# A change to a kernel

A Trainium2 kernel in Tile. Each change is traced through the code before it is run; then its result is given, and at the end why.

## The inputs

From the reference program:

~~~python
D_MODEL = 1024
BATCH = 1
SEQ = 512
DEPTH = 2
ATT_HEADS = 8
ATT_KV_HEADS = 2
HEAD_DIM = 64
IDX_HEADS = 8
IDX_DIM = 64
TOPK_MAX = 256
Q_BLOCK = 128
ROPE_THETA = 10000.0
RWKV_HEADS = 4
RWKV_HEAD = 64
RWKV_DECAY_LORA = 32
RWKV_A_LORA = 32
RWKV_MV_LORA = 32
RWKV_GATE_LORA = 64
RWKV_GN_EPS = 64e-5
GDN_HEADS = 4
GDN_HEAD = 64
GDN_CONV = 4
GDN_CHUNK = 64
D_FF = 2816
NORM_EPS = 1e-6
ATT_W = ATT_HEADS * HEAD_DIM
KV_W = ATT_KV_HEADS * HEAD_DIM
RWKV_W = RWKV_HEADS * RWKV_HEAD
GDN_W = GDN_HEADS * GDN_HEAD
MIX_W = ATT_W + RWKV_W + GDN_W
ATT_SPLITS = (ATT_W, KV_W, KV_W, IDX_HEADS * IDX_DIM, IDX_DIM, IDX_HEADS)
RWKV_SPLITS = (RWKV_W, RWKV_W, RWKV_W, RWKV_DECAY_LORA, RWKV_A_LORA, RWKV_GATE_LORA)
GDN_SPLITS = (GDN_W, GDN_W, GDN_W, GDN_W, GDN_HEADS, GDN_HEADS)
RWKV_IN = sum(RWKV_SPLITS)
GROUP_SPLITS = (sum(ATT_SPLITS), RWKV_IN, sum(GDN_SPLITS))
IN_W = sum(GROUP_SPLITS)
GRID_W = 64
CTX_LEN = 256
N_EVEN = (DEPTH + 1) // 2
N_ODD = DEPTH // 2
def setup_inputs(seed=0):
    out = dict(first_inputs(seed))
    for name, value in second_inputs(seed + 1).items():
        if name != "x":
            out[name + "_2"] = value
    return out
def setup_inputs(seed=0):
    import zlib
    import numpy as np
    out = dict(_drawn_inputs(seed))
    spreads = {}
    factors = {'att_q_norm': 8.0,
     'att_k_norm': 8.0,
     'rwkv_a0': 3.08,
     'rwkv_gn_w': 5.625,
     'rwkv_gn_b': 5.206,
     'rwkv_v0': 8.0,
     'rwkv_v_down': 7.233,
     'rwkv_v_up': 7.099,
     'gdn_o_norm': 4.679,
     'ctx_2': 6.401,
     'ada_b_2': 2.751,
     'norm1_g_2': 2.783,
     'norm2_g_2': 4.311,
     'q_norm_g_2': 8.0,
     'kv_norm_g_2': 8.0,
     'q_gain_2': 8.0,
     'k_gain_2': 8.0}
    for name, (base, spread) in spreads.items():
        noise = np.random.default_rng([zlib.crc32(name.encode()), seed]).standard_normal(out[name].shape)
        drawn = base * np.exp(spread * noise) if base else spread * noise
        out[name] = __import__('jax').numpy.asarray(drawn.astype(out[name].dtype))
    for name, factor in factors.items():
        out[name] = (out[name] * factor).astype(out[name].dtype)
    return out
~~~

## The kernel

This version passes the check below. Parts that the changes do not touch are left out, as marked.

~~~python
from contextlib import ExitStack, contextmanager
import math
import numpy as np
import concourse.bass as bass
import concourse.tile as tile
from concourse import mybir
from concourse._compat import with_exitstack
F32 = mybir.dt.float32
F32R = mybir.dt.float32r
I32 = mybir.dt.int32
BF16 = mybir.dt.bfloat16
AF = mybir.ActivationFunctionType
ALU = mybir.AluOpType
AX = mybir.AxisListType
D = 1024
T = 512
F = 2816
KD = D // 128
NF = F // 128
SL = 1024
EPS = 1e-6
# ... lines 22 to 28 stand in the diff
    same = (i[:, None] // 64) == (i[None, :] // 64)
    le = (i[:, None] <= i[None, :])
# ... lines 31 to 33 left out
    pos = np.arange(T, dtype=f)
# ... lines 35 to 62 left out
_PO = {}
# ... lines 64 to 78 left out
class Net:
    def __init__(self, ctx, tc, cst):
        self.ctx, self.tc, self.nc = ctx, tc, tc.nc
        nc = self.nc
        self.xp = ctx.enter_context(tc.tile_pool(name="xp", bufs=1))
        self.sm = ctx.enter_context(tc.tile_pool(name="sm", bufs=2))
        self.fp = ctx.enter_context(tc.tile_pool(name="fp", bufs=1))
        self.wraw = ctx.enter_context(tc.tile_pool(name="wraw", bufs=3))
        self.whi = ctx.enter_context(tc.tile_pool(name="whi", bufs=2))
        self.wlo = ctx.enter_context(tc.tile_pool(name="wlo", bufs=2))
        self.ps = ctx.enter_context(tc.tile_pool(name="ps", bufs=1, space=bass.MemoryType.PSUM))
        self.dr = ctx.enter_context(tc.tile_pool(name="dr", bufs=1, space=bass.MemoryType.DRAM))
        self.cst = self.xp.tile([128, _CN], F32, name="cst")
        self.reset = self.xp.tile([128, T], BF16, name="reset")
# ... lines 93 to 98 stand in the diff
    def phase(self):
        self.base += 400000
        self.next = {}
        self.tc.cur_priority = self.base
    @contextmanager
    def stream(self, tag, level):
        old, pri = self.tag, self.tc.cur_priority
        key = (tag, level)
        self.tag, self.tc.cur_priority = tag, self.next.get(key, self.base + int(level * 40000))
        yield
        self.next[key] = self.tc.cur_priority
        self.tag, self.tc.cur_priority = old, pri
    def c(self, name):
        o, n = _CO[name]
# ... lines 113 to 121 stand in the diff
    def slab(self, src, k, n):
        nc = self.nc
        raw = self.wraw.tile([128, SL], F32, tag="wraw", name="wraw")
        hi = self.whi.tile([128, SL], F32R, tag="whi", name="whi")
        lo = self.wlo.tile([128, SL], F32R, tag="wlo", name="wlo")
        nc.sync.dma_start(out=raw[:, :k * n].rearrange("p (k n) -> p k n", k=k), in_=src)
        nc.scalar.copy(out=hi[:, :k * n], in_=raw[:, :k * n])
# ... lines 129 to 136 left out
    def split(self, src, hi, lo):
        self.nc.scalar.copy(out=hi, in_=src)
        self.nc.vector.tensor_sub(out=lo, in0=src, in1=hi.bitcast(F32))
# ... lines 140 to 145 left out
        for _ in range(3):
# ... lines 147 to 150 left out
    def split_x(self, x, g):
        nc = self.nc
        hi, lo = [], []
# ... lines 154 to 171 left out
            nc.tensor.matmul(b[:, t * 128:(t + 1) * 128], lhsT=bc(rc[:, t:t + 1], [128, 128]), rhs=self.c("ident"),
                             start=(t == 0), stop=(t == nt - 1))
# ... lines 174 to 176 left out
    def sumsq(self, xs, w=T):
# ... lines 178 to 186 left out
    def split_mod(self, x, G, sh, w=T, tag="xs"):
        nc = self.nc
        _, r = self.rms(self.sumsq(x, w), "od", w // 128, EPS)
        per = T // w
        hi, lo = [], []
# ... lines 192 to 202 left out
    def ffn(self, x, xs, wg, wu, wd, scale):
        nc = self.nc
        xh, xl, r = xs
        hh, hl = [], []
        for f0 in range(0, NF, 2):
            tags = ("pj", "pj", "c", "c") if f0 % 4 == 0 else ("a", "a", "x", "x")
            pb = [[self.bank("pg", tags[2 * i + j]) for j in range(2)] for i in range(2)]
# ... lines 210 to 216 left out
            for i in range(2):
                t1, t2 = self.f("t1"), self.f("t2")
                if r is not None:
                    nc.vector.tensor_mul(out=t1, in0=pb[i][0], in1=r)
                    nc.scalar.activation(out=t1, in_=t1, func=AF.Silu)
                    nc.vector.tensor_mul(out=t2, in0=pb[i][1], in1=r)
                    nc.vector.tensor_mul(out=t2, in0=t1, in1=t2)
                else:
# ... lines 225 to 232 stand in the diff
        nc = self.nc
        nk = len(order)
        for half in range(2):
            pb = [self.bank(f"pd{d}", t) for d, t in enumerate(("a", "a", "x", "x") if (half == 0) == (first == "a") else ("pj", "pj", "c", "c"))]
            for i0 in range(0, nk, 2):
                f0 = order[i0]
                wh, wl = self.slab(w[f0 * 128:(f0 + 2) * 128, half * 512:(half + 1) * 512]
# ... lines 240 to 248 left out
class Mix:
    def __init__(self, net, l, x, par, w_in, lup, v_down, v_up, w_out, vfirst, fill=lambda: None):
# ... lines 251 to 253 left out
        self.sm = net.sm
        (self.xh, self.xl, self.r), self.rc = net.split_x(x, self.p("mix_norm"))
        xd = n.dr.tile([128, KD, T], F32, name=f"xd{l}")
        for k in range(KD):
            nc.sync.dma_start(out=xd[:, k], in_=x[k])
        self.lp = net.xp.tile([128, 256], F32, tag="lp", name="lp")
        nc.scalar.dma_start(out=self.lp, in_=lup)
        if l:
            self.v_down, self.v_up = v_down, v_up
# ... lines 263 to 268 stand in the diff
            self.kr.append(self.rwkv_kr(0))
        with chain("x", 1):
            self.index_in()
        with chain("a"):
            self.kr.append(self.rwkv_kr(1))
# ... lines 274 to 304 stand in the diff
            for i in (4, 5, 6, 7):
                self.yh[i], self.yl[i] = n.f("yh", F32R), n.f("yl", F32R)
                n.split(self.y[i], self.yh[i], self.yl[i])
        x[:] = [n.f("x", tag="x") for _ in range(KD)]
        with n.stream("w", 5):
            for k in range(KD):
                nc.sync.dma_start(out=x[k], in_=xd[:, k])
# ... lines 312 to 315 left out
    def proj_fm(self, c0, n=128):
        with self.n.stream("w", 2):
# ... lines 318 to 321 left out
            P = self.n.f("pz")
            self.nc.vector.tensor_mul(out=P[:n], in0=b[:n], in1=self.r[:n])
        return P
    def proj_tm(self, c0, evac, tiles=range(4)):
        with self.n.stream("w", 2):
            bs = [self.n.bank("pt") for _ in range(2)]
            for kh in range(2):
                wh, wl = self.n.slab(self.w_in[kh * 512:(kh + 1) * 512, c0:c0 + 256].rearrange("(k p) n -> p k n", p=128), 4, 256)
                for j, t in enumerate(tiles):
                    o = bs[j // 2][:, (j % 2) * 256:(j % 2 + 1) * 256]
                    for k in range(4):
                        kk = kh * 4 + k
                        ts = slice(t * 128, (t + 1) * 128)
# ... lines 335 to 343 left out
        self.nc.tensor.transpose(out, in_, self.n.c("ident")[:in_.shape[0], :in_.shape[0]])
# ... lines 345 to 351 left out
        nc.scalar.copy(out=self.xt, in_=b[:, :320].rearrange("p (t c) -> p t c", t=4))
    def rope_tables(self, g):
# ... lines 354 to 360 left out
        for h in range(2):
            o, s = slice(h * 32, h * 32 + 32), slice(32 - h * 32, 64 - h * 32)
            nc.gpsimd.tensor_mul(out=b[:, :, o], in0=sd[:, :, o], in1=bc(g3[:, :, s], [128, 4, 32]))
        return a, b
# ... lines 365 to 371 stand in the diff
            nc.vector.tensor_mul(out=u3[:, :, o], in0=x3[:, :, s], in1=w(b[:, o]))
        nc.gpsimd.tensor_mul(out=out, in0=x3, in1=w(a))
        nc.vector.tensor_add(out=out, in0=out, in1=u3)
    def stack_q(self, x):
# ... lines 376 to 380 left out
        for e in range(2):
            q = self.n.f("qs", F32R)
            src = b[e * 64:(e + 1) * 64]
# ... lines 384 to 387 left out
    def proj_q(self, c0, tiles=range(4)):
# ... lines 389 to 393 left out
    def index_in(self):
        nc, n = self.nc, self.n
        sm = self.sm
# ... lines 397 to 437 left out
    def att_in(self):
        nc, n, sm = self.nc, self.n, self.sm
        kk, sq = n.f("kk"), n.f("ksq")
        self.v = n.f("v").rearrange("p (t c) -> p t c", t=4)
        def evac(t, b):
            nc.scalar.activation(out=kk[:, t * 128:(t + 1) * 128], in_=b[:, 0:128], func=AF.Copy, scale=self.rc[:, t:t + 1])
            nc.scalar.activation(out=self.v[:, t], in_=b[:, 128:256], func=AF.Copy, scale=self.rc[:, t:t + 1])
        self.proj_tm(592, evac)
        yield
        nc.scalar.activation(out=sq, in_=kk, func=AF.Square, scale=0.125)
        kss = n.s([128, 8], "kss", 1)
        nc.vector.tensor_reduce(out=kss, in_=sq.rearrange("p (h c) -> p h c", c=64), axis=AX.X, op=ALU.add)
        krs = n.rsqrt(kss, 8, EPS)
        ka, kb = self.rope_tables(self.p("k_norm"))
        b = [n.bank("kT") for _ in range(2)]
        for t in range(4):
            kr = n.f("kr")[:, :256].rearrange("p (g a c) -> p g a c", g=2, a=2)
            self.rope(kk[:, t * 128:(t + 1) * 128], ka[:, t], kb[:, t], 2, kr[:, :, 0, :])
            s = bc(krs[:, 2 * t:2 * t + 2].rearrange("p (g o) -> p g o", o=1), [128, 2, 64])
            nc.vector.tensor_mul(out=kr[:, :, 1, :], in0=kr[:, :, 0, :], in1=s)
            nc.gpsimd.tensor_copy(out=kr[:, :, 0, :], in_=kr[:, :, 1, :])
            for g in range(2):
                self.tr(b[g][:, t * 128:(t + 1) * 128], kr[:, g].rearrange("p a c -> p (a c)"))
        self.kh = [n.f(f"kh{g}", F32R) for g in range(2)]
        self.kl = [n.f(f"kl{g}", F32R) for g in range(2)]
        for g in range(2):
            n.split(b[g], self.kh[g], self.kl[g])
        self.qab = self.rope_tables(self.p("q_norm"))
        self.q = self.proj_q(848)
        qss = n.s([128, 32], "qss", 1)
        for t in range(4):
            sq = n.f("qsq")
            nc.scalar.activation(out=sq, in_=self.q[t], func=AF.Square, scale=0.125)
            nc.vector.tensor_reduce(out=qss[:, t * 8:(t + 1) * 8], in_=sq.rearrange("p (h c) -> p h c", c=64), axis=AX.X, op=ALU.add)
# ... lines 472 to 493 stand in the diff
                                               op0=ALU.add, op1=ALU.max, accum_out=mx[:, h:h + 1])
                c = slice(t * 8 + h, t * 8 + h + 1)
                hs = slice(h, h + 1)
                nc.vector.scalar_tensor_tensor(out=nb[:, hs], in0=mx[:, hs], scalar=-1.0, in1=qsc[:, c], op0=ALU.mult, op1=ALU.mult)
# ... lines 498 to 518 stand in the diff
        nc, n, sm = self.nc, self.n, self.sm
        n.uid += 1
        s1 = n.dr.tile([64, 2064], F32, name=f"s1_{n.uid}")
        s2 = n.dr.tile([2, 64, 256], F32, name=f"s2_{n.uid}")
# ... lines 523 to 526 left out
        for th in range(2):
# ... lines 528 to 538 left out
                                 in1=bc(X[:, s:s + 1, 0:m], [64, a, m]))
            nc.vector.tensor_add(out=X[:, s + 1:, 0:m], in0=X[:, s + 1:, 0:m], in1=tt)
# ... lines 541 to 555 stand in the diff
                L = G[th][e][:, :, 0:128]
                nc.vector.tensor_mul(out=L, in0=L, in1=w2(n.c("off16")))
# ... lines 558 to 563 left out
                fin(th, b.rearrange("p (i c) -> p i c", i=4))
        ST = self.half("ST")
# ... lines 566 to 574 stand in the diff
        else:
            prod(XT0, v, lambda h, b: nc.vector.tensor_mul(
# ... lines 577 to 579 left out
        es = lambda e: slice(e * 64, e * 64 + 64)
        tok = lambda th, u: slice(th * 256 + u * 128, th * 256 + u * 128 + 128)
        bR = n.bank("bR")
        for th, u, e in blocks:
# ... lines 584 to 589 left out
        for th in range(2):
            nc.gpsimd.memset(M[th], 0.0)
            nc.gpsimd.memset(B[th], 0.0)
        for cp in range(2):
# ... lines 594 to 605 left out
            for th in range(2):
                for e in range(2):
                    v = lambda a: a[es(e), cp::2, es(e)]
                    src = lambda a: b[es(e), a * 256 + th * 128:a * 256 + (th + 1) * 128].rearrange("p (u k) -> p u k", u=2)
# ... lines 610 to 613 left out
        for th, u, e in blocks:
# ... lines 615 to 633 left out
        self.nc.scalar.copy(out=w.rearrange("p (i c) -> p i c", i=8), in_=bc(y.rearrange("p (i o) -> p i o", o=1), [128, 8, 64]))
# ... lines 635 to 643 left out
    def shifted(self, c0, j, out):
        nc = self.nc
        P = self.proj_fm(c0)
        nc.scalar.activation(out=out, in_=P, func=AF.Copy, scale=self.omu[:, j:j + 1])
        nc.vector.scalar_tensor_tensor(out=out[:, 1:T], in0=P[:, 0:T - 1], scalar=self.p("mu", j), in1=out[:, 1:T],
                                       op0=ALU.mult, op1=ALU.add)
        return out
    def rwkv_in(self):
        nc, n = self.nc, self.n
        c0 = self.c0r = 1360
# ... lines 654 to 660 stand in the diff
        self.vs = [self.shifted(c0 + 512 + hp * 128, 4 + hp, n.f(f"v{hp}", tag="ca"[hp])) for hp in range(2)]
# ... lines 662 to 687 left out
    def rwkv(self, hp):
# ... lines 689 to 702 stand in the diff
        sq = n.f("sq")
        nc.scalar.activation(out=sq, in_=k, func=AF.Square, scale=self.p("k_k", hp))
# ... lines 705 to 707 left out
        nc.vector.scalar_tensor_tensor(out=kkn, in0=k, scalar=self.p("k_k", hp), in1=b, op0=ALU.mult, op1=ALU.mult)
# ... lines 709 to 721 left out
        AR = [n.f("AR").rearrange("p (u a c) -> p u a c", u=2, a=2) for _ in range(2)]
        hv = lambda x, th: x[:, th * 256:(th + 1) * 256].rearrange("p (u c) -> p u c", u=2)
        for th in range(2):
            nc.vector.scalar_tensor_tensor(out=AR[th][:, :, 0, :], in0=hv(kkn, th), scalar=-1.0, in1=hv(e1, th), op0=ALU.mult, op1=ALU.mult)
            nc.vector.tensor_mul(out=AR[th][:, :, 1, :], in0=hv(r, th), in1=hv(e3, th))
        be, ka = n.f("be"), n.f("ka")
# ... lines 728 to 736 left out
        R = self.half("R")
# ... lines 738 to 740 left out
        b8 = b.rearrange("p (i c) -> p i c", i=8)
        for th in range(2):
            nc.scalar.copy(out=R[th][:, :, 0:64], in_=b8[:, th * 4:th * 4 + 4])
        BH, KH, V = [n.f(nm).rearrange("p (i c) -> p i c", i=8) for nm in ("BH", "KH", "V")]
        nc.scalar.copy(out=BH, in_=self.to_tm(bh))
        nc.scalar.copy(out=KH, in_=self.to_tm(kh))
# ... lines 747 to 777 stand in the diff
        bY = yield from self.core(GB, R, BH, RT, pc, (KH, V))
        y0, y = n.f("y0"), n.f("y")
        nc.vector.tensor_add(out=y0, in0=bY, in1=YE)
        b = n.bank("cen")
        nc.tensor.matmul(b, lhsT=n.c("cen"), rhs=y0, start=True, stop=True)
        nc.scalar.copy(out=y, in_=b)
        sq = n.f("sq")
        nc.scalar.activation(out=sq, in_=y, func=AF.Square)
        rs = n.rsqrt(self.compact(sq, "sel64"), 8, 64e-5)
# ... lines 787 to 794 stand in the diff
        o, t = self.n.f(name), self.n.f("cv")
        nc.scalar.activation(out=t, in_=P, func=AF.Copy, scale=self.p("conv", 18 + j))
        for i in range(3):
            d = 3 - i
            nc.vector.scalar_tensor_tensor(out=t[:, d:T], in0=P[:, 0:T - d], scalar=self.p("conv", i * 6 + j), in1=t[:, d:T],
                                           op0=ALU.mult, op1=ALU.add)
# ... lines 801 to 803 left out
    def gdn_in(self):
        nc, n, sm = self.nc, self.n, self.sm
# ... lines 806 to 828 left out
    def gdn(self, hp):
        nc, n, sm, c0, g, eg = self.nc, self.n, self.sm, self.c0g, self.gg, self.eg
        hs = slice(2 * hp, 2 * hp + 2)
# ... lines 832 to 839 left out
        for src in (k, q):
# ... lines 841 to 854 left out
        for j, (src, sc) in enumerate(((k, rk), (q, rq))):
# ... lines 856 to 860 left out
        R = self.half("R")
        KH = n.f("KH").rearrange("p (i c) -> p i c", i=8)
# ... lines 863 to 865 left out
        for th in range(2):
            nc.vector.tensor_mul(out=R[th][:, :, 0:64], in0=b[:, th * 4:th * 4 + 4], in1=w8(kgs[:, th * 4:th * 4 + 4]))
        b = self.to_tm(v)
        for th in range(2):
# ... lines 870 to 872 left out
        for th in range(2):
# ... lines 874 to 878 left out
            for e in range(2):
# ... lines 880 to 888 left out
                es = slice(e * 64, e * 64 + 64)
# ... lines 890 to 895 left out
        nc.scalar.copy(out=w.rearrange("p (t e c) -> p t e c", t=4, e=2),
                              in_=bc(g[:, :, hs].rearrange("p t (e o) -> p t e o", o=1), [128, 4, 2, 64]))
# ... lines 898 to 902 left out
        bY = yield from self.core(GA, R, KH, qg, pc, beta=self.beta[:, :, hs].rearrange("p t (e o) -> p t e o", o=1))
        y = n.f("y")
        nc.scalar.copy(out=y, in_=bY)
        sq = n.f("sq")
# ... lines 907 to 913 stand in the diff
        self.n, self.tc, self.nc, self.par = net, net.tc, net.nc, par
        self.sm = net.sm
        self.tr = lambda out, in_: self.nc.tensor.transpose(out, in_, net.c("ident")[:in_.shape[0], :in_.shape[0]])
# ... lines 917 to 919 left out
    def ada(self, w, l):
# ... lines 921 to 931 left out
                raw = [n.wraw.tile([128, SL], F32, tag="wraw", name="wraw") for _ in range(2)]
# ... lines 933 to 947 left out
        G = n.xp.tile([128, 3, 8], F32, name=f"G{l}")
        for i, (c, j, nm) in enumerate(((0, 1, "norm1_g"), (0, 4, "norm2_g"), (1, 1, "norm1_g"))):
# ... lines 950 to 954 left out
    def proj(self, w, c0, m, hi, lo, width=T):
# ... lines 956 to 961 left out
    def gained(self, xs, g, w):
        nc, n = self.nc, self.n
        hs, ls = [], []
# ... lines 965 to 973 left out
    def latent_kv(self, w_in, hi, lo, w, pe):
# ... lines 975 to 982 left out
        nc.scalar.copy(out=t[:32, :w], in_=b[:32, :w])
# ... lines 984 to 986 left out
        nc.scalar.copy(out=pe, in_=b[:, 0:w // 4].rearrange("p (t c) -> p t c", c=32))
        rc, _ = n.rms(n.sumsq(ckv, w), "okv", w // 128, EPS)
# ... lines 989 to 995 stand in the diff
        cw = self.p("conv_w")
        nc.scalar.activation(out=t, in_=P, func=AF.Copy, scale=cw[:, 4 + j:5 + j])
        for i, to, fr in ((0, slice(1, T), slice(0, T - 1)), (2, slice(0, T - 1), slice(1, T))):
            nc.vector.scalar_tensor_tensor(out=t[:, to], in0=P[:, fr], scalar=cw[:, i * 4 + j:i * 4 + j + 1], in1=t[:, to],
                                           op0=ALU.mult, op1=ALU.add)
        nc.vector.tensor_mul(out=t, in0=t, in1=gate)
        return t
    def rope32(self, dst, src, t, nh):
# ... lines 1004 to 1009 left out
        for a in range(2):
            for b in range(2):
                nc.vector.tensor_mul(out=u[:, :, a, b], in0=s5[:, :, a, 1 - b], in1=bc(sn[:, :, a, b], [128, nh, 8]))
        nc.vector.tensor_mul(out=dst, in0=src, in1=bc(cos2[:, t:t + 1], [128, nh, 32]))
        nc.vector.tensor_add(out=dst, in0=dst, in1=u.rearrange("p h a b c -> p h (a b c)"))
# ... lines 1015 to 1020 stand in the diff
        with n.stream("c", 0):
            ct = [n.f("ctx") for _ in range(4)]
            for k in range(4):
                nc.sync.dma_start(out=ct[k].rearrange("p (k c) -> p k c", k=2), in_=ctx[:, 2 * k:2 * k + 2])
# ... lines 1025 to 1030 stand in the diff
            cq = [n.f("cq") for _ in range(3)]
            for j in range(3):
                nc.scalar.copy(out=cq[j], in_=self.proj(w_in, j * 128, 128, hh, hl))
            qrc, _ = n.rms(n.sumsq(cq), "oq", 4, EPS)
            qh, ql = self.gained(cq, self.p("q_norm_g"), T)
            lat[0], krc[0] = self.latent_kv(w_in, hh, hl, T, pe[:, 0:4])
        with n.stream("w", 3):
            ys.append(conv(0))
        with n.stream("c", 0):
# ... lines 1040 to 1045 left out
            for hp in range(4):
                wh, wl = n.slab(w_uq[:, hp * 192:(hp + 1) * 192].rearrange("(k p) n -> p k n", p=128), 3, 192)
                for th in range(2):
                    b = n.bank("q96")
                    for tt in range(2):
                        ts = slice((2 * th + tt) * 128, (2 * th + tt + 1) * 128)
# ... lines 1052 to 1071 left out
            nc.vector.tensor_scalar(out=qsc, in0=n.rsqrt(qss, 32, EPS), scalar1=96 ** -0.5, scalar2=None, op0=ALU.mult)
            pess = n.s([128, 6], "pess", 1)
            sq = n.f("pesq")[:, :192].rearrange("p (t c) -> p t c", t=6)
            nc.scalar.activation(out=sq, in_=pe, func=AF.Square, scale=96 ** -0.5)
            nc.vector.tensor_reduce(out=pess, in_=sq, axis=AX.X, op=ALU.add)
            nc.vector.tensor_mul(out=pe, in0=pe, in1=bc(kg[:, 64:96].rearrange("p (o c) -> p o c", o=1), [128, 6, 32]))
# ... lines 1078 to 1084 stand in the diff
                for t in range(6):
                    (lh, ll), ts = lat[t // 4], slice((t % 4) * 128, (t % 4 + 1) * 128)
                    b = n.bank("kv")
                    for k in range(2):
                        nc.tensor.matmul(b, lhsT=lh[k][:, ts], rhs=wh[:, k], start=(k == 0), stop=False)
                        nc.tensor.matmul(b, lhsT=lh[k][:, ts], rhs=wl[:, k], start=False, stop=False)
                        nc.tensor.matmul(b, lhsT=ll[k][:, ts], rhs=wh[:, k], start=False, stop=(k == 1))
                    b3 = b.rearrange("p (h a c) -> p h a c", h=4, a=2)
                    for a, d in enumerate((kn, V)):
                        nc.scalar.activation(out=d[t][:, half * 4:half * 4 + 4], in_=b3[:, :, a], func=AF.Copy,
                                             scale=krc[t // 4][:, t % 4:t % 4 + 1])
# ... lines 1096 to 1105 left out
        yh, yl = [None] * 8, [None] * 8
# ... lines 1107 to 1110 left out
        def keys(hp):
            Qs, Ks = [], []
            for e in range(2):
                b = n.bank("qT", "x")
                for t in range(4):
                    self.tr(b[:96, t * 128:(t + 1) * 128], q[hp][t // 2][:, t % 2, e])
                Qs.append((n.f("Qh", F32R)[:96], n.f("Ql", F32R)[:96]))
                n.split(b[:96], *Qs[e])
            k2 = []
            for th in range(3):
                k2.append(n.f("k2", tag="c")[:, 0:384].rearrange("p (t h c) -> p t h c", t=2, h=2))
                for tt in range(2):
                    t = 2 * th + tt
                    rs = krs[:, t, 2 * hp:2 * hp + 2].rearrange("p (h o) -> p h o", o=1)
                    nc.vector.tensor_mul(out=k2[th][:, tt, :, 0:64], in0=kn[t][:, 2 * hp:2 * hp + 2], in1=bc(rs, [128, 2, 64]))
                    nc.gpsimd.tensor_mul(out=k2[th][:, tt, :, 64:96], in0=bc(per[:, t:t + 1], [128, 2, 32]), in1=bc(rs, [128, 2, 32]))
            for e in range(2):
                b = n.bank("kT", "x")
                for t in range(4):
                    self.tr(b[:96, t * 128:(t + 1) * 128], k2[t // 2][:, t % 2, e])
                Ks.append((n.f("Kh", F32R)[:96], n.f("Kl", F32R)[:96]))
                n.split(b[:96], *Ks[e])
            b = n.bank("kT", "x")
            for e in range(2):
                for t in range(2):
                    self.tr(b[:96, (2 * e + t) * 128:(2 * e + t + 1) * 128], k2[2][:, t, e])
            Kc = (n.f("Kh", F32R)[:96], n.f("Kl", F32R)[:96])
            n.split(b[:96], *Kc)
            return Qs, [[Ks[e], tuple(k[:, e * 256:(e + 1) * 256] for k in Kc)] for e in range(2)]
        def attend(hp, Qs, Ks, t):
            ts = slice(t * 128, (t + 1) * 128)
            pT = [[None] * 2 for _ in range(2)]
            for e in range(2):
# ... lines 1144 to 1156 left out
                nc.vector.scalar_tensor_tensor(out=m[:, 3:4], in0=m[:, 2:3], scalar=-1.0, in1=c, op0=ALU.mult, op1=ALU.mult)
                ps = []
                for s, w in enumerate((T, 256)):
                    p = n.f("p2", tag="w")
                    nc.scalar.activation(out=p[:, :w], in_=bs[s][:, :w], func=AF.Exp, bias=m[:, 3:4], scale=c, accum_out=se[:, s:s + 1])
# ... lines 1162 to 1168 stand in the diff
                    for i in range(w // 128):
                        nc.tensor.matmul(b[:, i * 128:(i + 1) * 128], lhsT=ps[s][:, i * 128:(i + 1) * 128], rhs=dg,
                                         start=(i == 0), stop=(i == w // 128 - 1))
                    pT[e][s] = n.f("pT2", tag="c")
                    (nc.scalar.copy if s else nc.vector.tensor_copy)(out=pT[e][s][:, :w], in_=b[:, :w])
# ... lines 1174 to 1178 left out
            n.split(o[:, 0:128], yh[hp][:, ts], yl[hp][:, ts])
        with n.stream("a", 1):
            sets = [keys(0)]
            for hp in range(4):
                yh[hp], yl[hp] = n.f("yh", F32R, "xs"), n.f("yl", F32R, "xs")
# ... lines 1184 to 1191 stand in the diff
        hh, hl, _ = n.split_mod(x, self.G[1][:, 0], self.mv(1, 0))
        dh, dl = n.slab(cd.rearrange("(k p) n -> p k n", p=128), 2, 512)
        A = []
        for g in range(4):
            for t in range(4):
                ts = slice(t * 128, (t + 1) * 128)
                b = n.bank("f1", "pcaca"[len(A) % 5] + ("j" if len(A) % 5 == 0 else ""))
                for k in range(2):
# ... lines 1200 to 1206 stand in the diff
        Fh, Fl = [None] * 8, [None] * 8
        for half in range(2):
            banks = [n.bank("f2", tg) for tg in (("pj", "pj", "c", "c") if half == 0 else ("a", "a", "x", "x"))]
# ... lines 1210 to 1231 left out
def kernel_body(ctx: ExitStack, tc: tile.TileContext, a: dict, out: bass.AP):
# ... lines 1233 to 1246 left out
    for l in range(2):
        par = pars[l]
        P = lambda nm: par[:, _PO[nm][0]:_PO[nm][0] + 8]
# ... lines 1250 to 1275 left out
        for nm in ("w0", "a0", "k_k", "k_a", "r_k", "gn_w", "gn_b"):
            d[nm] = fm(i[f"rwkv_{nm}"][l])
        par.append(np.concatenate([d[k] for k, _ in _PF], 1))
    A, R = 1352, 1352 + 896
# ... lines 1280 to 1314 left out
~~~

## The check

Each version is built for the chip and then run in the instruction-level simulator with its race detector on. The run must end, and the outputs must be finite and agree with the reference within bounds. A version can fail by a data race, a semaphore race, a deadlock, NaN or inf, wrong values, a read of memory that it has not written, or a refusal by the build. The simulator fills memory that was never written with NaN and refuses most reads of bytes that still belong to an earlier tile. Tile gives a tile its slot at its first write; tiles of one tag take their slots in the order in which the code first writes them, while other ready work may be reordered; a deadlock over slots is found when the kernel is built. The race detector takes semaphore waits and drains, with what follows from them, as order. Queue order serves between TensorE's matmuls and transposes, except in the row-tile case below; on another engine it does not order a compute instruction's write after an earlier compute instruction's read, whatever the distance. It also counts as data races, when nothing orders them, two engines on one PSUM bank and 32-partition quadrant, reads included; two matmuls from different row tiles of one tiling mode into one bank and quadrant; and two Pool instructions in which different Q7 cores both read or both write the same 16 partitions, the cores being counted from each operand's start partition. A wait on an engine's compute instruction covers its earlier compute instructions. Most reads of SBUF or PSUM bytes last written under another tensor's name are refused, padding included.

## Change 1, to the kernel above

~~~diff
--- before.py
+++ after.py
@@ -22,7 +22,7 @@
 DEC = math.exp(-0.5)
 BIG = 1e30
 SEL = -3e38
-NXS, NC, NA, NW = 16, 24, 20, 6
+BUFS = {"xs": 16, "x": 8, "w": 4, "c": 17, "a": 17, "g": 12}
 BANKS = {"pj": 2, "c": 2, "a": 2, "x": 2}
 def _const_table():
     i = np.arange(128)
@@ -93,6 +93,7 @@
         nc.gpsimd.memset(self.reset, 1.0)
         nc.gpsimd.memset(self.reset[:, 0:T:64], 0.0)
         self.uid = 0
+        self.tags = ["cag"[i % 3] for i in range(33)] + ["c", "a"] * 5 + ["g"]
         self.tag = "w"
         self.base = 0
         self.next = {}
@@ -113,9 +114,9 @@
         return self.cst[:, o:o + n]
     def f(self, name="f", dt=F32, tag=None):
         tag = tag or self.tag
-        return self.fp.tile([128, T], dt, tag=tag, name=name, bufs={"xs": NXS, "c": NC, "a": NA, "w": NW, "x": KD}[tag])
+        return self.fp.tile([128, T], dt, tag=tag, name=name, bufs=BUFS[tag])
     def bank(self, name="bank", tag=None):
-        tag = tag or ("pj" if self.tag == "w" else self.tag)
+        tag = tag or {"w": "pj", "g": "x"}.get(self.tag, self.tag)
         return self.ps.tile([128, 512], F32, tag=tag, name=name, bufs=BANKS[tag])
     def s(self, shape, name, bufs=2):
         return self.sm.tile(shape, F32, tag=f"{self.tag}_{name}", name=name, bufs=bufs)
@@ -225,8 +226,7 @@
                     nc.scalar.activation(out=t1, in_=pb[i][0], func=AF.Silu)
                     nc.vector.tensor_mul(out=t2, in0=pb[i][1], in1=t1)
                 for l in (hh, hl):
-                    n = len(hh) + len(hl)
-                    l.append(self.f("h", F32R, "a" if n % 2 == 0 and n < 2 * NA else "c"))
+                    l.append(self.f("h", F32R, self.tags[len(hh) + len(hl)]))
                 self.split(t2, hh[-1], hl[-1])
         self.down(x, hh, hl, wd, list(range(NF)), scale)
     def down(self, x, hh, hl, w, order, scale, first="a"):
@@ -263,6 +263,10 @@
         self.kr = []
         self.y, self.yh, self.yl = [None] * 8, [None] * 8, [None] * 8
         chain = lambda tag="c", level=0: n.stream(tag, level)
+        def go(part, tag="c", level=0):
+            with n.stream(tag, level):
+                next(part, None)
+        r0, r1, g0, g1, at = self.rwkv(0), self.rwkv(1), self.gdn(0), self.gdn(1), self.att_in()
         self.misc()
         with chain():
             self.rwkv_in()
@@ -274,31 +278,27 @@
         with chain("x", 1):
             for t in range(1, 4):
                 self.index(t)
-        def go(part, tag="c", level=0):
-            with n.stream(tag, level):
-                return next(part, True)
-        r0, r1, g0, g1, at = self.rwkv(0), self.rwkv(1), self.gdn(0), self.gdn(1), self.att_in()
         go(r0)
         go(r1, "a")
+        go(at, "g", 1)
         with chain():
             self.gdn_in()
         go(g0)
-        go(at, "a", 3)
         go(r0)
+        go(at, "g", 1)
+        go(g1, "a")
         go(r1, "a")
         go(g0)
-        go(at, "a", 3)
-        go(g1)
+        go(g1, "a")
+        with chain("g", 1):
+            self.att(0, "x", "x")
+            self.att(1, "x", "x")
         go(g0)
-        with chain("a", 3):
-            self.att(0)
-        go(g1)
-        with chain("a", 3):
-            self.att(1)
-        go(g1)
-        with chain("a", 3):
-            for t in range(2, 4):
-                self.att(t)
+        go(g1, "a")
+        with chain("g", 1):
+            self.att(2, "x", "pj")
+            self.att(3, "x", "pj")
+            self.att_out()
         with n.stream("w", 4):
             fill()
         with n.stream("c", 1):
@@ -365,7 +365,7 @@
     def rope(self, x, a, b, nh, out):
         nc = self.nc
         x3 = x.rearrange("p (h c) -> p h c", h=nh)
-        u3 = self.n.f("rpu")[:, :nh * 64].rearrange("p (h c) -> p h c", h=nh)
+        u3 = self.n.f("rpu", tag="x")[:, :nh * 64].rearrange("p (h c) -> p h c", h=nh)
         w = lambda m: bc(m.rearrange("p (o c) -> p o c", o=1), [128, nh, m.shape[1]])
         for h in range(2):
             o, s = slice(h * 32, h * 32 + 32), slice(32 - h * 32, 64 - h * 32)
@@ -472,22 +472,28 @@
         qrs = n.rsqrt(qss, 32, EPS)
         self.qsc = n.s([128, 32], "qsc", 1)
         nc.vector.tensor_scalar(out=self.qsc, in0=qrs, scalar1=0.125, scalar2=None, op0=ALU.mult)
+        self.o = []
+    def att_out(self):
+        n = self.n
         for i in range(4):
             self.yh[i], self.yl[i] = n.f(f"yh{i}", F32R, "xs"), n.f(f"yl{i}", F32R, "xs")
-    def att(self, t):
+            for t in range(4):
+                ts = slice(t * 128, (t + 1) * 128)
+                n.split(self.o[t][:, i * 128:(i + 1) * 128], self.yh[i][:, ts], self.yl[i][:, ts])
+    def att(self, t, sb, pb):
         nc, n, sm = self.nc, self.n, self.sm
         self.rope(self.q[t], self.qab[0][:, t], self.qab[1][:, t], 8, self.q[t].rearrange("p (h c) -> p h c", h=8))
         qs = self.stack_q(self.q[t])
         w = (t + 1) * 128
         mx, nb, se, ri = [n.s([128, 8], f"sx{j}") for j in range(4)]
-        o = n.bank("o", "x")
+        o = n.bank("o", pb)
         qsc = self.qsc
         for g in range(2):
-            p = [n.f("p") for _ in range(4)]
-            dg = [n.s([128, 128], "dg", 4) for _ in range(4)]
+            p = [n.f("p", tag="x") for _ in range(4)]
+            dg = [n.sm.tile([128, 128], F32, tag="dg", name="dg", bufs=4) for _ in range(4)]
             for r in range(4):
                 h = g * 4 + r
-                b = n.bank("s")
+                b = n.bank("s", sb)
                 nc.tensor.matmul(b[:, :w], lhsT=qs[h], rhs=self.kh[g][:, :w], start=True, stop=False)
                 nc.tensor.matmul(b[:, :w], lhsT=qs[h], rhs=self.kl[g][:, :w], start=False, stop=True)
                 nc.vector.tensor_tensor_reduce(out=p[r][:, :w], in0=b[:, :w], in1=self.msk[t], scale=1.0, scalar=-3e38,
@@ -498,21 +504,21 @@
                 nc.scalar.activation(out=p[r][:, :w], in_=p[r][:, :w], func=AF.Exp, bias=nb[:, hs],
                                      scale=qsc[:, c], accum_out=se[:, hs])
                 nc.vector.reciprocal(out=ri[:, hs], in_=se[:, hs])
-                nc.vector.tensor_scalar(out=dg[r], in0=n.c("ident"), scalar1=ri[:, hs], scalar2=None, op0=ALU.mult)
+                nc.scalar.activation(out=dg[r], in_=n.c("ident"), func=AF.Copy, scale=ri[:, hs])
             for s in range(t + 1):
-                b = n.bank("pT", "x")
+                b = n.bank("pT", pb)
                 for r in range(4):
                     nc.tensor.matmul(b[:, r * 128:(r + 1) * 128], lhsT=p[r][:, s * 128:(s + 1) * 128], rhs=dg[r],
                                      start=(r == 0), stop=(r == 3))
-                pT = n.f("pT")
+                pT = n.f("pT", tag="x")
                 (nc.scalar.copy if s % 2 else nc.vector.tensor_copy)(out=pT, in_=b)
                 for e in range(2):
                     nc.tensor.matmul(o[e * 64:(e + 1) * 64, g * 256:(g + 1) * 256],
                                      lhsT=self.v[:, s, g * 64:g * 64 + 64],
                                      rhs=pT.rearrange("p (a e q) -> p a e q", a=2, e=2)[:, :, e, :],
                                      start=(s == 0 and g == 0), stop=(s == t and g == 1))
-        for i in range(4):
-            n.split(o[:, i * 128:(i + 1) * 128], self.yh[i][:, t * 128:(t + 1) * 128], self.yl[i][:, t * 128:(t + 1) * 128])
+        self.o.append(n.f("oe"))
+        nc.scalar.copy(out=self.o[t], in_=o)
     def half(self, name):
         return [self.n.f(name).rearrange("p (i c) -> p i c", i=4) for _ in range(2)]
     def core(self, G, R, KH, RT, PC, extra=None, beta=None):
@@ -541,15 +547,17 @@
         nc.vector.tensor_copy(out=x16[:, 1].rearrange("p (c r) -> p c r", c=16), in_=X.rearrange("p r c -> p c r"))
         q.dma_start(out=s2.rearrange("a p c -> p a c"), in_=x16)
         xs2 = n.f("xs16")
-        X0, XT0 = self.half("X0"), self.half("XT0")
         m16 = n.c("m16").rearrange("p (o g c) -> p o g c", o=1, g=8)
-        for a, t in enumerate((X0, XT0)):
-            xs = xs2[:, a * 128:(a + 1) * 128].rearrange("p (i c) -> p i c", i=8)
-            q.dma_start(out=xs, in_=s2[a].rearrange("(i g) (r c) -> g r i c", i=8, r=16))
+        xs = [xs2[:, a * 128:(a + 1) * 128].rearrange("p (i c) -> p i c", i=8) for a in range(2)]
+        for a in range(2):
+            q.dma_start(out=xs[a], in_=s2[a].rearrange("(i g) (r c) -> g r i c", i=8, r=16))
+        def expand(xs, t):
             for th in range(2):
                 nc.vector.tensor_mul(out=t[th].rearrange("p i (g c) -> p i g c", g=8),
                                      in0=bc(xs[:, th * 4:th * 4 + 4].rearrange("p i (o c) -> p i o c", o=1), [128, 4, 8, 16]),
                                      in1=bc(m16, [128, 4, 8, 16]))
+        X0 = self.half("X0")
+        expand(xs[0], X0)
         w2 = lambda m, k=2: bc(m.rearrange("p (o c) -> p o c", o=1), [128, k, m.shape[1]])
         for th in range(2):
             for e in range(2):
@@ -566,9 +574,11 @@
         prod(X0, lambda th, i: G[th][i % 2][:, i // 2, 0:128], lambda h, b: nc.scalar.copy(out=ST[h], in_=b))
         v = R
         for _ in range(3):
-            w = self.half("v")
+            w = self.half("v") if v is R else v
             prod(ST, v, lambda h, b: nc.vector.tensor_add(out=w[h], in0=b, in1=R[h]))
             v = w
+        XT0 = self.half("XT0")
+        expand(xs[1], XT0)
         WU = self.half("WU")
         if beta is None:
             prod(XT0, v, lambda h, b: nc.scalar.copy(out=WU[h], in_=b))
@@ -654,7 +664,7 @@
         self.omu, self.oka = n.s([128, 7], "omu", 1), n.s([128, 2], "oka", 1)
         nc.vector.tensor_scalar(out=self.omu, in0=self.p("mu"), scalar1=-1.0, scalar2=1.0, op0=ALU.mult, op1=ALU.add)
         nc.vector.tensor_scalar(out=self.oka, in0=self.p("k_a"), scalar1=-1.0, scalar2=1.0, op0=ALU.mult, op1=ALU.add)
-        lo = self.lo = n.f("lo")
+        lo = self.lo = n.f("lo", tag="w")
         self.shifted(c0 + 768, 6, lo)
         nc.scalar.activation(out=lo[0:32], in_=lo[0:32], func=AF.Tanh)
         nc.scalar.activation(out=lo[64:128], in_=lo[64:128], func=AF.Sigmoid)
@@ -689,14 +699,13 @@
         nc, n, c0, v = self.nc, self.n, self.c0r, self.vs[hp]
         k, r = self.kr[hp]
         z = []
-        for j in (slice(0, 32), slice(32, 64), slice(64, 128)):
+        for j in (slice(0, 32), slice(32, 64)):
             b = n.bank("z")
             nc.tensor.matmul(b, lhsT=self.lp[j, hp * 128:(hp + 1) * 128], rhs=self.lo[j], start=True, stop=True)
             z.append(b)
-        sg, a, g = n.f("sg"), n.f("a"), n.f("g")
+        sg, a = n.f("sg"), n.f("a")
         nc.scalar.activation(out=sg, in_=z[0], func=AF.Sigmoid, bias=self.p("w0", hp))
         nc.scalar.activation(out=a, in_=z[1], func=AF.Sigmoid, bias=self.p("a0", hp))
-        nc.scalar.copy(out=g, in_=z[2])
         cs = n.f("cs")
         nc.vector.tensor_tensor_scan(out=cs, data0=n.reset, data1=sg, initial=0.0, op0=ALU.mult, op1=ALU.add)
         nc.vector.tensor_sub(out=sg, in0=cs, in1=sg)
@@ -747,31 +756,32 @@
         nc.scalar.copy(out=V, in_=self.to_tm(v))
         mask = n.cst[:, _CO["strict"][0]:_CO["strict"][0] + 256]
         m2 = bc(mask.rearrange("p (o c) -> p o c", o=1), [128, 2, 256])
-        GB, GK = [[[n.f(nm).rearrange("p (u c) -> p u c", u=2) for e in range(2)] for th in range(2)] for nm in ("GB", "GK")]
-        for src, dst in ((be, GB), (ka, GK)):
-            for th in range(2):
-                for e in range(2):
-                    es = slice(e * 64, e * 64 + 64)
-                    b = n.bank("G")
-                    for u in range(2):
-                        t = th * 2 + u
-                        nc.tensor.matmul(b[:, u * 256:(u + 1) * 256], lhsT=src[es, t * 128:(t + 1) * 128],
-                                         rhs=AR[th][es, u].rearrange("p a c -> p (a c)"), start=(u == 0), stop=(u == 1))
-                    nc.vector.tensor_mul(out=dst[th][e], in0=b.rearrange("p (u c) -> p u c", u=2), in1=m2)
-        b = n.bank("LV")
-        for i in range(8):
-            th, u, e = i // 4, i // 2 % 2, i % 2
-            nc.tensor.matmul(b[:, i * 64:(i + 1) * 64], lhsT=GK[th][e][:, u, 0:128], rhs=V[:, i], start=(i == 0), stop=(i == 7))
-        b8 = b.rearrange("p (i c) -> p i c", i=8)
+        GB = [[n.f("GB").rearrange("p (u c) -> p u c", u=2) for e in range(2)] for th in range(2)]
+        def within(src, dst, th):
+            for e in range(2):
+                es = slice(e * 64, e * 64 + 64)
+                b = n.bank("G")
+                for u in range(2):
+                    t = th * 2 + u
+                    nc.tensor.matmul(b[:, u * 256:(u + 1) * 256], lhsT=src[es, t * 128:(t + 1) * 128],
+                                     rhs=AR[th][es, u].rearrange("p a c -> p (a c)"), start=(u == 0), stop=(u == 1))
+                nc.vector.tensor_mul(out=dst[e], in0=b.rearrange("p (u c) -> p u c", u=2), in1=m2)
         for th in range(2):
-            nc.scalar.copy(out=R[th][:, :, 64:128], in_=b8[:, th * 4:th * 4 + 4])
-        b = n.bank("YE")
-        for i in range(8):
-            th, u, e = i // 4, i // 2 % 2, i % 2
-            nc.tensor.matmul(b[e * 64:(e + 1) * 64, (th * 2 + u) * 128:(th * 2 + u + 1) * 128], lhsT=V[:, i], rhs=GK[th][e][:, u, 128:256],
-                             start=(i < 2), stop=(i > 5))
+            within(be, GB[th], th)
         YE = n.f("YE")
-        nc.scalar.copy(out=YE, in_=b)
+        for th in range(2):
+            GK = [n.f("GK").rearrange("p (u c) -> p u c", u=2) for e in range(2)]
+            within(ka, GK, th)
+            b = n.bank("LV")
+            for i in range(4):
+                nc.tensor.matmul(b[:, i * 64:(i + 1) * 64], lhsT=GK[i % 2][:, i // 2, 0:128], rhs=V[:, th * 4 + i], start=(i == 0), stop=(i == 3))
+            nc.scalar.copy(out=R[th][:, :, 64:128], in_=b[:, 0:256].rearrange("p (i c) -> p i c", i=4))
+            b = n.bank("YE")
+            for i in range(4):
+                u, e = i // 2, i % 2
+                nc.tensor.matmul(b[e * 64:(e + 1) * 64, u * 128:(u + 1) * 128], lhsT=V[:, th * 4 + i], rhs=GK[e][:, u, 128:256],
+                                 start=(i < 2), stop=(i > 1))
+            nc.scalar.copy(out=YE[:, th * 256:(th + 1) * 256], in_=b[:, 0:256])
         RT = n.f("RT")
         for th in range(2):
             nc.gpsimd.tensor_copy(out=hv(RT, th), in_=AR[th][:, :, 1, :])
@@ -787,8 +797,10 @@
         nc.vector.tensor_mul(out=y, in0=y, in1=self.spread(rs))
         nc.scalar.activation(out=y, in_=y, func=AF.Identity, scale=self.p("gn_w", hp), bias=self.p("gn_b", hp))
         nc.vector.tensor_add(out=y, in0=y, in1=bon)
+        b = n.bank("z")
+        nc.tensor.matmul(b, lhsT=self.lp[64:128, hp * 128:(hp + 1) * 128], rhs=self.lo[64:128], start=True, stop=True)
         self.y[4 + hp] = n.f("yo", tag="xs")
-        nc.vector.tensor_mul(out=self.y[4 + hp], in0=y, in1=g)
+        nc.vector.tensor_mul(out=self.y[4 + hp], in0=y, in1=b)
     def conv(self, c0, j, name):
         nc = self.nc
         P = self.proj_fm(c0)
@@ -907,7 +919,7 @@
         nc.scalar.activation(out=sq, in_=y, func=AF.Square)
         rs = n.rsqrt(self.compact(sq, "sel64"), 8, EPS)
         nc.vector.scalar_tensor_tensor(out=y, in0=y, scalar=self.p("o_norm", 0), in1=self.spread(rs), op0=ALU.mult, op1=ALU.mult)
-        self.y[6 + hp] = n.f("yo", tag="xs" if hp == 0 else "c")
+        self.y[6 + hp] = n.f("yo", tag="xs")
         nc.vector.tensor_mul(out=self.y[6 + hp], in0=y, in1=z)
 class Block2:
     def __init__(self, net, par):
@@ -989,7 +1001,7 @@
         return self.gained(ckv, self.p("kv_norm_g"), w), rc
     def conv(self, w_in, hh, hl, j):
         nc, n = self.nc, self.n
-        gate, P, t = [n.f(nm) for nm in ("gate", "cz", "cv")]
+        gate, P, t = n.f("gate"), n.f("cz"), n.f("cv", tag="g")
         nc.scalar.copy(out=gate, in_=self.proj(w_in, 672 + j * 128, 128, hh, hl))
         nc.scalar.copy(out=P, in_=self.proj(w_in, 672 + 512 + j * 128, 128, hh, hl))
         nc.vector.tensor_mul(out=P, in0=self.proj(w_in, 672 + 1024 + j * 128, 128, hh, hl), in1=P)
@@ -1015,6 +1027,7 @@
     def mla(self, x, ctx, w_in, w_uq, w_ukv, w_o):
         nc, n, sm = self.nc, self.n, self.sm
         G, mv = self.G[0], self.mv
+        xd = n.dr.tile([128, KD, T], F32, name="xd2")
         px = n.xp.tile([128, 12, 32], F32, tag="px", name="px")
         pe, per = px[:, 0:6], px[:, 6:12]
         lat, krc = [None] * 2, [None] * 2
@@ -1025,6 +1038,8 @@
             ch, cl, _ = n.split_mod([ct[k // 2][:, (k % 2) * 256:(k % 2 + 1) * 256] for k in range(KD)], G[:, 2], mv(0, 0, 1), 256, "c")
             lat[1], krc[1] = self.latent_kv(w_in, ch, cl, 256, pe[:, 4:6])
         hh, hl, _ = n.split_mod(x, G[:, 0], mv(0, 0))
+        for k in range(KD):
+            nc.sync.dma_start(out=xd[:, k], in_=x[k])
         conv = lambda j: self.conv(w_in, hh, hl, j)
         ys = []
         with n.stream("a", 0):
@@ -1078,7 +1093,7 @@
             for t in range(4):
                 self.rope32(per[:, t:t + 1], pe[:, t:t + 1], t, 1)
             nc.vector.tensor_copy(out=per[:, 4:6], in_=pe[:, 4:6])
-            kn, V = [[n.f(nm).rearrange("p (h c) -> p h c", h=8) for _ in range(6)] for nm in ("kn", "V")]
+            kn, V = [[n.f(nm, tag=tg).rearrange("p (h c) -> p h c", h=8) for _ in range(6)] for nm, tg in (("kn", "c"), ("V", "x"))]
             kss = n.s([128, 48], "kss2", 1)
             for half in range(2):
                 wh, wl = n.slab(w_ukv[:, half * 512:(half + 1) * 512].rearrange("(k p) n -> p k n", p=128), 2, 512)
@@ -1162,7 +1177,7 @@
                     ps.append(p)
                 nc.vector.tensor_add(out=se[:, 2:3], in0=se[:, 0:1], in1=se[:, 1:2])
                 nc.vector.reciprocal(out=se[:, 3:4], in_=se[:, 2:3])
-                dg = n.s([128, 128], "dg", 4)
+                dg = n.sm.tile([128, 128], F32, tag="dg", name="dg", bufs=4)
                 nc.vector.tensor_scalar(out=dg, in0=n.c("ident"), scalar1=se[:, 3:4], scalar2=None, op0=ALU.mult)
                 for s, w in enumerate((T, 256)):
                     b = n.bank("pT2", "pj")
@@ -1184,8 +1199,12 @@
                 for t in range(4):
                     attend(hp, *sets[hp], t)
                     if t == 0 and hp < 3:
-                        sets.append(keys(hp + 1))
+                        with n.stream("ga"[hp % 2], 1):
+                            sets.append(keys(hp + 1))
+        x[:] = [n.f("x", tag="x") for _ in range(KD)]
         with n.stream("w", 4):
+            for k in range(KD):
+                nc.sync.dma_start(out=x[k], in_=xd[:, k])
             n.down(x, yh, yl, w_o, [4, 5, 6, 7, 0, 1, 2, 3], mv(0, 2), "p")
     def fourier(self, x, cd, ct, w_f):
         nc, n = self.nc, self.n
@@ -1200,7 +1219,7 @@
                     nc.tensor.matmul(b, lhsT=hh[2 * g + k][:, ts], rhs=dh[:, k], start=(k == 0), stop=False)
                     nc.tensor.matmul(b, lhsT=hh[2 * g + k][:, ts], rhs=dl[:, k], start=False, stop=False)
                     nc.tensor.matmul(b, lhsT=hl[2 * g + k][:, ts], rhs=dh[:, k], start=False, stop=(k == 1))
-                tag = "c" if len(A) < 12 else "a"
+                tag = "c" if len(A) < 8 else "a" if len(A) < 15 else "g"
                 a, c = n.f("Ah", F32R, tag), n.f("Al", F32R, tag)
                 n.split(b, a, c)
                 A.append((a, c))
~~~

### Trace

1. Hunks in order.
 - Constants: pools become xs 16, x 8, w 4, c 17, a 17, g 12.
 - `self.tags`: 44 letters for the `ffn` hidden tiles.
 - `f`/`bank`: tag g, whose PSUM tag is x.
 - `Mix`: generators made earlier; `at` and attention move to g, `g1` to a.
 - `rope`: `rpu` in x.
 - `att`: `o` copied to `oe`; `att_out` splits later; `p`, `pT` in x; `dg` made on ScalarE.
 - `core`: `XT0` expanded later, `v` reused in place.
 - `rwkv`: `lo` in w, gate matmul moved to the end, `GK` built per half.
 - `gdn`: both outputs in xs.
 - `mla`: residual spilled to `xd2` and reloaded, V in x, `keys` alternating g/a, `cv` in g.
 - `fourier`: tags of A redistributed.

2. Space. Old [128, 512] slots: 16+24+20+6+8 = 74. New: 16+8+4+17+17+12 = 74, 2 KiB each, so `fp` does not grow. `dg` had four 512-byte buffers under one `a_` tag and now has four under `dg`. The new `g_` and `a_` names in `sm` whose shapes are printed are mostly 8 to 32 floats; the growth looks small and the total cannot be formed.

3. `ffn`. n runs 0, 1, 2, ... 43. The first 33 give 11 each of c, a, g; the next ten give 5 c and 5 a; n = 43 gives g. Totals are c 16, a 16, g 12 against 17, 17, 12. `len(hh) + len(hl)` is taken before each append, so the last index is 43 of 44. The temporaries `t1`, `t2` use w, two per trip of four slots.

4. Attention slots in g. After `att_in`: v 1, kh 2, kl 2, `qab` 1, q 4 = 10; `qsq` makes 11. In `att(0)`, are two `qs` too many? `stack_q` fills a bank from q[0] before the `src = b[e * 64:(e + 1) * 64]` copies, so q[0] is released first: 9 + 2 = 11. For t = 1: 6 + q 2 + qs 2 + oe 1 = 11. For t = 3, with `qab` read for the last time: 5 + 0 + 2 + 3 = 10. The last `oe` finds qs done. `att_out` writes only xs tiles. The count takes one tile per q table set and one per `qs`.

5. Attention PSUM. For t = 0, 1, `o` keeps one x bank and "s" and "pT" take turns on the other. "s" ends with the `tensor_tensor_reduce`, "pT" with its copy; neither needs a third. For t = 2, 3, `o` and "pT" are in pj and "s" has x. Projections come earlier in the code and `fill()` later, so no pj producer stands behind `o`. In `att_in` the two `kT` banks take both x banks; no other x bank is requested before `n.split(b[g], ...)`, the rotation and scaling being SBUF work.

6. x SBUF slots in attention: four `p` and one `pT` at a time. The tags of the masks are not printed. With three indexed masks (t = 1..3) the sum would be 8 of 8, and the next head group's `p` waits only for the previous group's matmuls.

7. `dg`: ScalarE Copy with a [128,1] scale computes ident × ri. The Trainium skill's ScalarE page allows per-partition pointer scales, and `evac` uses the same form. Value unchanged.

8. `core` in place. From the second trip `w is v`; `prod` reads v[th] and `fin(th, b)` writes w[th]. Would half 0's write alter half 1's input? `fin` is called inside the half loop with that half's bank; `v` consists of two separate tiles and its products are blockwise, so half 1 does not use v[0]. The VectorE add reads the finished bank, hence follows the reads of v. `expand(xs[1], XT0)` uses `xs16`, loaded earlier in full by `q.dma_start`. Its slot lives longer while X0 dies before `v` is made.

9. `GK` by halves. Old i = 0..7 gave th = i//4, u = i//2%2, e = i%2. New i = 0..3 gives `GK[i % 2][:, i // 2]` and `V[:, th * 4 + i]`, the same. YE: i = 0 and 1 start on partitions 0-63 and 64-127, different quadrants, so neither clears the other's written bits; i = 2, 3 write fresh columns there, with bits clear, and overwrite. Both 256-column halves of YE are written before `tensor_add`. `within` uses row halves e = 0, 1, each in its own bank, and bank reuse waits for the VectorE read.

10. c and a slots in rwkv at GK: ka 1, AR 2, BH/KH/V 3, R 2, GB 4, bon 1, YE 1, GK 2 = 16 of 17. In `core`: twelve carried, xs16, X0 or v 2, ST 2 = 17. The interleaving `go(r0)`, `go(g0)`, `go(r0)` adds gdn tiles, but where `core` yields and what `gdn` holds before its first yield is left out. Removals against the old code (lo, g, XT0, two GK, fresh v pairs) match the shrinkage from 24. Chain a now has the same order as c: r1, g1, r1, g1.

11. Gate bank. `z` is written, then `self.y[4 + hp] = n.f("yo", tag="xs")` may wait until the 16 xs tiles are free. Does holding one c bank form a cycle? Releasing xs needs the later projections, which use pj banks and w tiles. The other c bank remains for intervening work. `y` was finished through `spread` before, so no operand waits in turn. For r1, `at` and `g1`'s first part are placed before its end. A late gdn projection would be in unseen lines. The operands are legal: one PSUM input on VectorE, `lo` rows 64-128 made by Sigmoid, `lp` loaded whole.

12. w slots: `lo` stays for both rwkv chains; perhaps `r` as well. `proj_fm` needs one `pz` at a time, and slots come from the free pool, so rotation does not wait for `lo`. In `mla`, `conv` takes gate and cz, and attention two `p2` per e: both fit four.

13. xs. y[4..7] take 4, `att_out` 8: 12 of 16, after the input split is consumed. y[4..7] are split into c, 8 tiles.

14. `mla`. x is stored after `split_mod` and reloaded to fresh tiles; Tile orders the `xd2` read after its write. "xd2" does not clash with xd0, xd1. V takes 6 of x's 8 slots; the new x waits for the last attend, which does not read x. `x[:]` keeps the caller's list.

15. c in `mla`: q 8, kn 6, and up to 4 for `lat[1]` if unpacked: 18 of 17? kn[5]'s first write would wait while holding one c bank. Half 1's matmuls at t = 4, 5 need only the other bank, existing kn[0..4] and V, then free `lat[1]`. No cycle closes. Later, q 8 + kn 6 + k2 3 = 17; once `keys(0)` has read q[0], q shrinks and the four `pT2` fit.

16. `keys`: 10 tiles per set. a holds sets 0 and 2, g sets 1 and 3. The four `cv` in g would make 14 of 12 if still live, but the splits of `ys` appear to be in the unseen lines before `keys`; they go to xs and need no key. Set 2 waits for set 0's attends, which come earlier in the code.

17. `fourier`: c 8 pairs = 16, a 7 pairs = 14, g 1 pair = 2; all fit. The tags of Fh, Fl are left out.

18. Weighing: no index or ordering fault was found. The main exposure is a slot deadlock in the tighter c, a and g pools, partly behind unseen lines. The riskiest new access is the `yo` product holding PSUM `z` while it waits for xs, closed by the second c bank and projections that run in pj. The forecast is that the version should pass.

Verdict before the run: it passes the check (chance of passing: 73 in 100).

### Result

The version passed the check.

## Why change 1 passed

A near version deadlocked:

~~~text
DeadlockException: Deadlock detected!
Tile v_3635 (needed by I-3642, InstTensorTensor from kernel.py::576) is waiting for a slot of tag 'c' of pool 'fp' (bufs=17); all of that tag's slots are held by BH_3474, GB_3495, GB_3496, GB_3497, GB_3498, KH_3475, RT_3560, R_3465, R_3466, ST_3621, ST_3622, V_3476, XT0_3609, XT0_3610, YE_3515, bon_3436, g_3395.
Tile GK_3907 (needed by I-3915, InstTensorTensor from kernel.py::765) is waiting for a slot of tag 'a' of pool 'fp' (bufs=15); all of that tag's slots are held by AR_3838, AR_3839, BH_3864, GB_3885, GB_3886, GB_3887, GB_3888, GK_3906, KH_3865, R_3855, R_3856, V_3866, bon_3826, g_3785, ka_3845.
[cut]
~~~

From that version to this one (the hunks that bear on the fault; 2 others are left out):

~~~diff
--- before.py
+++ after.py
@@ -23,5 +23,5 @@
 BIG = 1e30
 SEL = -3e38
-BUFS = {"xs": 16, "x": 8, "w": 4, "c": 17, "a": 15, "g": 14}
+BUFS = {"xs": 16, "x": 8, "w": 4, "c": 17, "a": 17, "g": 12}
 BANKS = {"pj": 2, "c": 2, "a": 2, "x": 2}
 def _const_table():
@@ -548,13 +548,15 @@
         q.dma_start(out=s2.rearrange("a p c -> p a c"), in_=x16)
         xs2 = n.f("xs16")
-        X0, XT0 = self.half("X0"), self.half("XT0")
         m16 = n.c("m16").rearrange("p (o g c) -> p o g c", o=1, g=8)
-        for a, t in enumerate((X0, XT0)):
-            xs = xs2[:, a * 128:(a + 1) * 128].rearrange("p (i c) -> p i c", i=8)
-            q.dma_start(out=xs, in_=s2[a].rearrange("(i g) (r c) -> g r i c", i=8, r=16))
+        xs = [xs2[:, a * 128:(a + 1) * 128].rearrange("p (i c) -> p i c", i=8) for a in range(2)]
+        for a in range(2):
+            q.dma_start(out=xs[a], in_=s2[a].rearrange("(i g) (r c) -> g r i c", i=8, r=16))
+        def expand(xs, t):
             for th in range(2):
                 nc.vector.tensor_mul(out=t[th].rearrange("p i (g c) -> p i g c", g=8),
                                      in0=bc(xs[:, th * 4:th * 4 + 4].rearrange("p i (o c) -> p i o c", o=1), [128, 4, 8, 16]),
                                      in1=bc(m16, [128, 4, 8, 16]))
+        X0 = self.half("X0")
+        expand(xs[0], X0)
         w2 = lambda m, k=2: bc(m.rearrange("p (o c) -> p o c", o=1), [128, k, m.shape[1]])
         for th in range(2):
@@ -573,7 +575,9 @@
         v = R
         for _ in range(3):
-            w = self.half("v")
+            w = self.half("v") if v is R else v
             prod(ST, v, lambda h, b: nc.vector.tensor_add(out=w[h], in0=b, in1=R[h]))
             v = w
+        XT0 = self.half("XT0")
+        expand(xs[1], XT0)
         WU = self.half("WU")
         if beta is None:
@@ -661,5 +665,5 @@
         nc.vector.tensor_scalar(out=self.omu, in0=self.p("mu"), scalar1=-1.0, scalar2=1.0, op0=ALU.mult, op1=ALU.add)
         nc.vector.tensor_scalar(out=self.oka, in0=self.p("k_a"), scalar1=-1.0, scalar2=1.0, op0=ALU.mult, op1=ALU.add)
-        lo = self.lo = n.f("lo")
+        lo = self.lo = n.f("lo", tag="w")
         self.shifted(c0 + 768, 6, lo)
         nc.scalar.activation(out=lo[0:32], in_=lo[0:32], func=AF.Tanh)
@@ -696,12 +700,11 @@
         k, r = self.kr[hp]
         z = []
-        for j in (slice(0, 32), slice(32, 64), slice(64, 128)):
+        for j in (slice(0, 32), slice(32, 64)):
             b = n.bank("z")
             nc.tensor.matmul(b, lhsT=self.lp[j, hp * 128:(hp + 1) * 128], rhs=self.lo[j], start=True, stop=True)
             z.append(b)
-        sg, a, g = n.f("sg"), n.f("a"), n.f("g")
+        sg, a = n.f("sg"), n.f("a")
         nc.scalar.activation(out=sg, in_=z[0], func=AF.Sigmoid, bias=self.p("w0", hp))
         nc.scalar.activation(out=a, in_=z[1], func=AF.Sigmoid, bias=self.p("a0", hp))
-        nc.scalar.copy(out=g, in_=z[2])
         cs = n.f("cs")
         nc.vector.tensor_tensor_scan(out=cs, data0=n.reset, data1=sg, initial=0.0, op0=ALU.mult, op1=ALU.add)
@@ -795,6 +798,8 @@
         nc.scalar.activation(out=y, in_=y, func=AF.Identity, scale=self.p("gn_w", hp), bias=self.p("gn_b", hp))
         nc.vector.tensor_add(out=y, in0=y, in1=bon)
+        b = n.bank("z")
+        nc.tensor.matmul(b, lhsT=self.lp[64:128, hp * 128:(hp + 1) * 128], rhs=self.lo[64:128], start=True, stop=True)
         self.y[4 + hp] = n.f("yo", tag="xs")
-        nc.vector.tensor_mul(out=self.y[4 + hp], in0=y, in1=g)
+        nc.vector.tensor_mul(out=self.y[4 + hp], in0=y, in1=b)
     def conv(self, c0, j, name):
         nc = self.nc
~~~

The easiest break was slot exhaustion in `core` at `v`. The message lists all 17 `c` slots there: BH, KH, V, four GB, two R, RT, YE, bon, `g`, two ST and two XT0. The first `v` tile found none. ST and R feed the product, while XT0, V and the rest are read later, so waiting cannot free them.

The new version removes `g` and XT0 from that point. The gate is multiplied at the end from bank `z`, and `XT0 = self.half("XT0")` comes after the `v` loop. Fourteen remain. The `xs16` tile, now kept for the later `expand`, and two `v` tiles make 17 of 17. `w = self.half("v") if v is R else v` uses the same pair on later trips. `lo`, now read until the end, sits in `w`; in `c` it would be an eighteenth.

In `a`, 15 holders including `g` blocked the second GK. Without `g`, both GK fit in 15, YE makes 16, and `core` needs 17, which `"a": 17` grants.

The deciding rule, from the check's statement of Tile and the message, is that a tile takes a slot at first write and a tag cannot exceed its `bufs`. The near version's build gave no program, so nothing of it reached a chip.

The trace in hindsight. The forecast was right. Step 10 decided it: 16 at GK, then 12 + 1 + 2 + 2 = 17 in `core`; step 8 supplied the late XT0. One claim in step 10 is false: the removals "match the shrinkage from 24". Those listed are 1 + 1 + 2 + 2 + 2 = 8, against a shrinkage of 7.

Unprinted lines or guesses carried parts of step 3 (the stream calling `ffn`), 6 (mask tags), 8 (`prod`), 10 (the `gdn` tiles and where `core` yields), 11, 12, 15 (`lat[1]`) and 16 (where `ys` is split). The pass settles that these slot and bank doubts cause no deadlock in this build; their exact occupancy stays unseen.

To carry over. When a change shrinks a Tile tag and moves first writes, list the tiles of that tag still awaiting a later read or write at each new first write. Include tiles the move keeps alive longer, such as `xs16` and `lo` here.
